# Attention heads: gate, query and key projections turned into generators interleaved with the score and value steps

A Trainium2 kernel in Tile, reviewed for correctness before it was run.

## The reference

~~~python
import jax, jax.numpy as jnp
from jax import lax
import numpy as np
D_MODEL = 2048
BATCH = 1
SEQ = 1024
DEPTH = 1
PLE_DIM = 256
ATT_HEADS = 16
ATT_HD = 64
ATT_W = ATT_HEADS * ATT_HD
ROT_DIM = ATT_HD // 4
ROPE_THETA = 500000.0
DILATION_CFG = ((128, 1), (512, 4), (2048, 16))
HG_HEADS = 8
HG_DK = 128
HG_DV = 128
HG_W = HG_HEADS * HG_DV
HG_F = HG_HEADS * HG_DK
HG_CHUNK = 64
MIX_W = ATT_W + HG_W
SPLITS = (ATT_W, ATT_W, ATT_W, ATT_W,
          HG_F, HG_F, HG_F, HG_W, HG_W)
IN_W = sum(SPLITS)
SPLIT_IDX = [int(i) for i in np.cumsum(SPLITS)[:-1]]
EPS = 1e-6
NEG = -1e30
kernel_name = 'hybrid_dilated_attn_hgrn2_parallel_block'
def rmsnorm(x, g):
    xf = x.astype(jnp.float32)
    y = xf * lax.rsqrt(jnp.mean(xf * xf, axis=-1, keepdims=True) + EPS)
    return (y * g.astype(jnp.float32)).astype(x.dtype)
def rope_partial(x, pos):
    inv = jnp.power(ROPE_THETA, -jnp.arange(0, ROT_DIM, 2, dtype=jnp.float32) / ROT_DIM)
    ang = pos.astype(jnp.float32)[..., None] * inv
    c = jnp.cos(ang)[:, :, None, :]
    s = jnp.sin(ang)[:, :, None, :]
    x1 = x[..., :ROT_DIM // 2]
    x2 = x[..., ROT_DIM // 2:ROT_DIM]
    return jnp.concatenate([x1 * c - x2 * s, x2 * c + x1 * s, x[..., ROT_DIM:]], axis=-1)
def dilated_band_attention(q, k, v, window, dilation):
    B, S, H, E = q.shape
    half = (window // 2) // dilation
    blk = half
    L = S // dilation
    nb = -(-L // blk)
    Lp = nb * blk
    def strided(t):
        t = t.reshape(B, L, dilation, H, E).transpose(0, 2, 3, 1, 4)
        return jnp.pad(t, ((0, 0), (0, 0), (0, 0), (0, Lp - L), (0, 0)))
    def neighbours(t):
        tp = jnp.pad(t, ((0, 0), (0, 0), (0, 0), (blk, blk), (0, 0)))
        parts = [tp[:, :, :, j * blk:j * blk + Lp].reshape(B, dilation, H, nb, blk, E) for j in range(3)]
        return jnp.concatenate(parts, axis=4)
    qb = strided(q).reshape(B, dilation, H, nb, blk, E)
    kb = neighbours(strided(k))
    vb = neighbours(strided(v))
    qa = jnp.arange(nb)[:, None] * blk + jnp.arange(blk)[None, :]
    ka = jnp.arange(nb)[:, None] * blk - blk + jnp.arange(3 * blk)[None, :]
    rel = ka[:, None, :] - qa[:, :, None]
    valid = (jnp.abs(rel) <= half) & (ka[:, None, :] >= 0) & (ka[:, None, :] < L)
    s = jnp.einsum('bdhnqe,bdhnke->bdhnqk', qb, kb)
    s = jnp.where(valid, s, NEG)
    m = jnp.max(s, axis=-1, keepdims=True)
    pe = jnp.exp(s - m)
    den = jnp.sum(pe, axis=-1)
    o = jnp.einsum('bdhnqk,bdhnke->bdhnqe', pe, vb) / den[..., None]
    lse = m[..., 0] + jnp.log(den)
    o = o.reshape(B, dilation, H, Lp, E)[:, :, :, :L].transpose(0, 3, 1, 2, 4).reshape(B, S, H, E)
    lse = lse.reshape(B, dilation, H, Lp)[:, :, :, :L].transpose(0, 3, 1, 2).reshape(B, S, H)
    return o, lse
def hgrn2_chunk_scan(q, k, v, g):
    B, S, H, K = q.shape
    V = v.shape[-1]
    C = HG_CHUNK
    N = S // C
    def chunks(t):
        return t.reshape(B, N, C, H, t.shape[-1]).transpose(1, 0, 3, 2, 4)
    tri = jnp.tril(jnp.ones((C, C), dtype=bool))
    def step(state, inp):
        qc, kc, vc, gc = inp
        b = jnp.cumsum(gc, axis=2)
        diff = b[:, :, :, None, :] - b[:, :, None, :, :]
        decay = jnp.exp(jnp.where(tri[:, :, None], diff, -jnp.inf))
        att = jnp.einsum('bhtk,bhsk,bhtsk->bhts', qc, kc, decay)
        o = (jnp.einsum('bhts,bhsv->bhtv', att, vc)
             + jnp.einsum('bhtk,bhkv->bhtv', qc * jnp.exp(b), state))
        b_last = b[:, :, -1:, :]
        state = (jnp.exp(b_last[:, :, 0, :])[..., None] * state
                 + jnp.einsum('bhsk,bhsv->bhkv', kc * jnp.exp(b_last - b), vc))
        return state, o
    s0 = jnp.zeros((B, H, K, V), dtype=q.dtype)
    _, o = lax.scan(step, s0, (chunks(q), chunks(k), chunks(v), chunks(g)))
    return o.transpose(1, 0, 3, 2, 4).reshape(B, S, H, V)
def hgrn2_direction(qh, vh, f_logit, lb):
    f = lb + (1.0 - lb) * jax.nn.sigmoid(f_logit)
    return hgrn2_chunk_scan(qh, 1.0 - f, vh, jnp.log(f))
def hybrid_layer(h, p_l, pos, w_in, w_out, g_pre, g_post, g_hg, lb_f, lb_b, w_pg, w_pp, g_ple):
    B, S, _ = h.shape
    f32 = jnp.float32
    u = rmsnorm(h, g_pre)
    z = u @ w_in
    aq, ak, av, ag, hq, hf_f, hf_b, hv, hg = jnp.split(z, SPLIT_IDX, axis=-1)
    def heads(t, n):
        return t.reshape(B, S, n, -1).astype(f32)
    q = rope_partial(heads(aq, ATT_HEADS), pos) * (ATT_HD ** -0.5)
    k = rope_partial(heads(ak, ATT_HEADS), pos)
    v = heads(av, ATT_HEADS)
    res = [dilated_band_attention(q, k, v, w, d) for (w, d) in DILATION_CFG]
    outs = jnp.stack([r[0] for r in res])
    lses = jnp.stack([r[1] for r in res])
    alpha = jax.nn.softmax(lses, axis=0)
    o_att = jnp.einsum('gbsh,gbshe->bshe', alpha, outs).reshape(B, S, ATT_W)
    y_att = o_att * jax.nn.silu(ag.astype(f32))
    qh = jax.nn.silu(heads(hq, HG_HEADS))
    vh = heads(hv, HG_HEADS)
    o_fw = hgrn2_direction(qh, vh, heads(hf_f, HG_HEADS), lb_f)
    o_bw = jnp.flip(hgrn2_direction(jnp.flip(qh, 1), jnp.flip(vh, 1),
                                    jnp.flip(heads(hf_b, HG_HEADS), 1), lb_b), 1)
    o_hg = rmsnorm(o_fw + o_bw, g_hg).reshape(B, S, HG_W)
    y_hg = o_hg * jax.nn.silu(hg.astype(f32))
    y = jnp.concatenate([y_att, y_hg], axis=-1).astype(h.dtype) @ w_out
    h = h + rmsnorm(y, g_post)
    gate = jax.nn.sigmoid((h @ w_pg).astype(f32))
    e = (p_l @ w_pp).astype(f32)
    h = h + rmsnorm((gate * e).astype(h.dtype), g_ple)
    return h
def setup_inputs(seed: int = 0) -> dict:
    key = jax.random.key(seed)
    ks = jax.random.split(key, 16)
    nrm = jax.random.normal
    x = nrm(ks[0], (BATCH, SEQ, D_MODEL), jnp.float32)
    p = nrm(ks[1], (DEPTH, BATCH, SEQ, PLE_DIM), jnp.float32)
    positions = (jnp.arange(SEQ, dtype=jnp.int32)[None, :]
                 + jax.random.randint(ks[2], (BATCH, 1), 0, 1024, dtype=jnp.int32))
    w_in = nrm(ks[3], (DEPTH, D_MODEL, IN_W), jnp.float32) * D_MODEL ** -0.5
    w_out = nrm(ks[4], (DEPTH, MIX_W, D_MODEL), jnp.float32) * MIX_W ** -0.5
    g_pre = 1.0 + 0.05 * nrm(ks[5], (DEPTH, D_MODEL), jnp.float32)
    g_post = 1.0 + 0.05 * nrm(ks[6], (DEPTH, D_MODEL), jnp.float32)
    g_hg = 1.0 + 0.05 * nrm(ks[7], (DEPTH, HG_DV), jnp.float32)
    lb_fwd = 0.1 * nrm(ks[8], (DEPTH + 1, HG_F), jnp.float32)
    lb_bwd = 0.1 * nrm(ks[9], (DEPTH + 1, HG_F), jnp.float32)
    w_pg = nrm(ks[10], (DEPTH, D_MODEL, D_MODEL), jnp.float32) * D_MODEL ** -0.5
    w_pp = nrm(ks[11], (DEPTH, PLE_DIM, D_MODEL), jnp.float32) * PLE_DIM ** -0.5
    g_ple = 1.0 + 0.05 * nrm(ks[12], (DEPTH, D_MODEL), jnp.float32)
    return {'x': x, 'p': p, 'positions': positions, 'w_in': w_in, 'w_out': w_out,
            'g_pre': g_pre, 'g_post': g_post, 'g_hg': g_hg, 'lb_fwd': lb_fwd, 'lb_bwd': lb_bwd,
            'w_pg': w_pg, 'w_pp': w_pp, 'g_ple': g_ple}
def reference(x, p, positions, w_in, w_out, g_pre, g_post, g_hg, lb_fwd, lb_bwd, w_pg, w_pp, g_ple):
    lb_f_all = jnp.cumsum(jax.nn.softmax(lb_fwd.astype(jnp.float32), axis=0), axis=0)
    lb_b_all = jnp.cumsum(jax.nn.softmax(lb_bwd.astype(jnp.float32), axis=0), axis=0)
    h = x
    for i in range(DEPTH):
        h = hybrid_layer(h, p[i], positions, w_in[i], w_out[i], g_pre[i], g_post[i], g_hg[i],
                         lb_f_all[i].reshape(HG_HEADS, HG_DK), lb_b_all[i].reshape(HG_HEADS, HG_DK),
                         w_pg[i], w_pp[i], g_ple[i])
    return h
_drawn_inputs = setup_inputs
def setup_inputs(seed=0):
    import zlib
    import numpy as np
    out = dict(_drawn_inputs(seed))
    spreads = {}
    factors = {'lb_fwd': 8.0, 'lb_bwd': 8.0}
    for name, (base, spread) in spreads.items():
        noise = np.random.default_rng([zlib.crc32(name.encode()), seed]).standard_normal(out[name].shape)
        drawn = base * np.exp(spread * noise) if base else spread * noise
        out[name] = __import__('jax').numpy.asarray(drawn.astype(out[name].dtype))
    for name, factor in factors.items():
        out[name] = (out[name] * factor).astype(out[name].dtype)
    return out
~~~

## The kernel before

This version passed the check below.

Parts that the change does not touch are left out, as marked.

~~~python
import math
from contextlib import ExitStack, nullcontext
import numpy as np
import concourse.bass as bass
import concourse.tile as tile
from concourse import mybir
from concourse.masks import make_identity
from concourse._compat import with_exitstack
F32 = mybir.dt.float32
F32R = mybir.dt.float32r
BF16 = mybir.dt.bfloat16
I32 = mybir.dt.int32
AF = mybir.ActivationFunctionType
ALU = mybir.AluOpType
AX = mybir.AxisListType
PSUM = bass.MemoryType.PSUM
DRAM = bass.MemoryType.DRAM
S = 1024
D = 2048
INW = 9216
KT = 16
NEG = -1e30
EPS = 1e-6
PLE = 256
NGB = 4
PRIO = 3000
# ... lines 27 to 32 left out
class Kern:
    def __init__(self, tc, ctx):
# ... lines 35 to 38 left out
        self.cp = ctx.enter_context(tc.tile_pool(name="cp", bufs=1))
        self.wp = ctx.enter_context(tc.tile_pool(name="wp", bufs=3))
        self.ps = ctx.enter_context(tc.tile_pool(name="ps", bufs=1, space=PSUM))
        self.dr = ctx.enter_context(tc.tile_pool(name="dr", bufs=1, space=DRAM))
        self.ident = self.cp.tile([128, 128], F32, name="ident")
# ... lines 44 to 49 left out
    def gb(self):
        return self.ps.tile([128, 512], F32, name="gb", tag="gb", bufs=NGB)
    def wk(self, name, shape=(128, 512)):
        return self.ps.tile(list(shape), F32, name=name, tag="wk", bufs=8 - NGB)
    def piece(self, src, shape, dst=None, prio=True, sub=None):
        nc = self.nc
        with self.tc.high_priority(offset=PRIO) if prio else nullcontext():
            raw = self.wp.tile([128] + shape, F32, name="raw", tag="raw", bufs=3)
            nc.sync.dma_start(raw, src)
            if dst is None:
                wh = self.wp.tile([128] + shape, F32R, name="wh", tag="wh", bufs=3)
                wl = self.wp.tile([128] + shape, F32R, name="wl", tag="wl", bufs=3)
                wb = self.wp.tile([128] + shape, BF16, name="wb", tag="wb", bufs=3)
# ... lines 63 to 67 left out
        return wh, wl, wb
    def group(self, *a):
        for _ in self.group_parts(*a):
            pass
    def group_parts(self, w_in, c0, sink, halves=(0, 1)):
        nc = self.nc
        pb = {hf: self.gb() for hf in halves}
# ... lines 75 to 89 left out
    def rstd(self, ss, inv_n, tag):
        nc = self.nc
        n = ss.shape[1]
        m = self.sp.tile([128, n], F32, name=tag + "m")
        r = self.sp.tile([128, n], F32, name=tag + "r")
        t = self.sp.tile([128, n], F32, name=tag + "t")
# ... lines 96 to 103 left out
    def rstd2(self, ss, inv_n, tag):
        nc = self.nc
        V = nc.vector
        n = ss.shape[1]
        m = self.sp.tile([128, n], F32, name=tag + "m")
        r = self.sp.tile([128, n], F32, name=tag + "r")
        t = self.sp.tile([128, n], F32, name=tag + "t")
# ... lines 111 to 128 left out
    def prenorm(self, x, g_pre, pool, tiles):
        nc = self.nc
        for t in tiles:
            xt = pool.tile([128, D], F32, name="xt", tag="xt", bufs=5)
            nc.sync.dma_start(xt, x[128 * t:128 * t + 128, :])
            if t == 0:
                self.gpre = pool.tile([128, D], F32, name="gpre", tag="gpre", bufs=1)
                nc.sync.dma_start(self.gpre, g_pre[0:1, :].to_broadcast([128, D]))
            jk = pool.tile([128, D], BF16, name="xj", tag="xj", bufs=1)
            ss = self.sp.tile([128, 1], F32, name="xss")
# ... lines 139 to 148 left out
    def hg_consts(self, lbs, g_hg):
        nc = self.nc
        V = nc.vector
# ... lines 152 to 160 left out
        for B in (1, 2, 4, 8):
            a = cp.tile([128, 32], I32, name=f"hgm{B}")
# ... lines 163 to 167 left out
        self.hlo = cp.tile([128, 32], I32, name="hglo")
        V.tensor_scalar(self.hlo, x, 16, None, op0=ALU.is_lt)
        self.lb = cp.tile([128, 2, 8], F32, name="lb")
        self.omlb = cp.tile([128, 2, 8], F32, name="omlb")
        for d, src in enumerate(lbs):
            t = self.sp.tile([128, 2, 8], F32, name="lbt")
            nc.scalar.dma_start(t, src.rearrange("r (h p) -> p r h", p=128))
            m = self.sp.tile([128, 8], F32, name="lbm")
# ... lines 176 to 178 left out
            e = self.sp.tile([128, 2, 8], F32, name="lbe")
# ... lines 180 to 184 left out
        self.ghg = cp.tile([128, 1], F32, name="ghg")
        nc.scalar.dma_start(self.ghg, g_hg.rearrange("o p -> p o"))
    def h2i(self, name):
        return self.sp.tile([128, 32], I32, name=name, bufs=1)
    def h2(self, name):
        return self.big.tile([128, 512], F32, name=name, tag="h2", bufs=5)
# ... lines 191 to 195 left out
    def hgrn(self, w_in, h, vsrc, yout):
        nc = self.nc
        V = nc.vector
        big = self.big
        ident = self.ident
        F2 = big.tile([128, 2, S], F32, name="F2", tag="F2", bufs=1)
        vt = big.tile([128, 8, 128], F32, name="hvt", tag="hvt", bufs=1)
# ... lines 203 to 213 left out
        q = big.tile([128, S], F32, name="hq", tag="hq", bufs=1)
        self.group(w_in, base, lambda hf, p: self.gate_evac(q[:, 512 * hf:512 * hf + 512], p))
        X = big.tile([128, S], F32, name="X", tag="X", bufs=2)
        O = big.tile([128, S], F32, name="O", tag="O", bufs=1)
        Q2 = big.tile([128, 2, S], F32, name="Q2", tag="Q2", bufs=1)
        KD = big.tile([128, S], F32, name="KD", tag="KD", bufs=1)
        TB = big.tile([128, 2032], F32, name="TB", tag="ht", bufs=1)
# ... lines 221 to 228 left out
        T = f2
        n = S
        toff = 0
        acc = big.tile([128, 8, 32], F32, name="hacc", tag="hacc", bufs=1)
# ... lines 233 to 240 left out
        B = 1
        slot = 1
        TT = lambda o, i, t: V.tensor_tensor(o, i, t, op=ALU.mult)
        while B < 128:
# ... lines 245 to 272 left out
            Xn = big.tile([128, S], F32, name="X", tag="X", bufs=2)
# ... lines 274 to 276 left out
            if B < 64:
# ... lines 278 to 283 left out
                TT(sap(o_, 2 * B, e), sap(x, 2 * B, e), sap(T, 3, [[4, n4], [0, B]]))
            else:
                e = [[2 * B, nb], [1, B]]
                nc.scalar.copy(sap(xn, B, e), sap(o_, B, e))
                TT(sap(xn, 0, e), sap(x, 0, e), sap(T, 1, [[2, nb], [0, B]]))
                TT(sap(o_, B, e), sap(x, B, e), sap(T, n, [[2, nb], [0, B]]))
            X = Xn
# ... lines 291 to 294 left out
            toff += 2 * nb
            nc.gpsimd.tensor_tensor(tn, sap(T, 0, [[n, 2], [2, nb]]), sap(T, 1, [[n, 2], [2, nb]]), op=ALU.mult)
            T = tn
            n = nb
            B *= 2
        ATT = big.tile([128, 8, 128], F32, name="ATT", tag="KD", bufs=1)
# ... lines 301 to 305 left out
        def tr(src, name, tag, eng):
            dst = big.tile([128, 8, 128], F32, name=name, tag=tag, bufs=1)
            for hf in range(2):
# ... lines 309 to 312 left out
                eng(dst[:, 4 * hf:4 * hf + 4], p)
            return dst
        kt = [tr(X, "hk0", "hq", nc.scalar.copy), None]
        kt[1] = tr(O, "hk1", "hv", V.tensor_copy)
        ST = []
        for d in range(2):
            st = big.tile([128, 8, 128], F32, name="hst", tag="X", bufs=2)
            order = list(range(7)) if d == 0 else list(range(7, 0, -1))
            prev = None
            for g in (order[:4], order[4:]):
                p = self.wk("pu", (128, 4, 128))
                for i, c in enumerate(g):
                    nc.tensor.matmul(p[:, i], kt[d][:, c], vt[:, c], start=True, stop=True)
                for i, c in enumerate(g):
                    j = c if d == 0 else c - 1
                    if prev is None:
                        V.tensor_copy(st[:, j], p[:, i])
                    else:
                        V.scalar_tensor_tensor(st[:, j], st[:, prev], T[:, d, c:c + 1], p[:, i], op0=ALU.mult, op1=ALU.add)
                    prev = j
            ST.append(st)
        gt = big.tile([128, S], F32, name="hgt", tag="gt", bufs=1)
        self.group(w_in, base + 4096, lambda hf, p: self.gate_evac(gt[:, 512 * hf:512 * hf + 512], p))
        ss = self.sp.tile([128, 8], F32, name="hss")
        po = []
# ... lines 338 to 358 left out
        def finish():
            for hf in range(2):
                p2 = self.wk("po2")
                for i in range(4):
                    nc.tensor.transpose(p2[:, 128 * i:128 * i + 128], ons[hf][:, 128 * i:128 * i + 128], ident)
                yt = self.h2("hyt")
                V.scalar_tensor_tensor(yt, p2, self.ghg, gt[:, 512 * hf:512 * hf + 512], op0=ALU.mult, op1=ALU.mult)
                nc.sync.dma_start(yout[:, 512 * hf:512 * hf + 512], yt)
        self.rest = finish
    def att_consts(self, positions):
        nc = self.nc
        V = nc.vector
# ... lines 371 to 373 left out
        def ts(name, src, s1, op0, s2=None, op1=None, dt=I32):
            t = sp.tile([128, 1], dt, name=name, bufs=1)
            V.tensor_scalar(t, src, s1, s2, op0=op0, **({} if op1 is None else {"op1": op1}))
            return t
        p_i = sp.tile([128, 1], I32, name="api", bufs=1)
        nc.gpsimd.iota(p_i, pattern=[[0, 1]], base=0, channel_multiplier=1)
        b = ts("ab", p_i, 31, ALU.bitwise_and)
        rho = ts("arho", p_i, 5, ALU.arith_shift_right)
        tl = ts("atl", b, 4, ALU.mult)
        V.tensor_tensor(tl, tl, rho, op=ALU.add)
        pf = sp.tile([128, 1], F32, name="apf", bufs=1)
        V.tensor_copy(pf, p_i)
        tf = sp.tile([128, 1], F32, name="atf", bufs=1)
        V.tensor_copy(tf, tl)
        MK = big.tile([128, 768], F32, name="amask")
        e = self.h2("ae").bitcast(I32)[:, :384]
        nc.gpsimd.iota(e, pattern=[[1, 384]], base=-128, channel_multiplier=0)
        d = self.h2("ad")[:, :384]
        V.tensor_scalar(d, e, pf, None, op0=ALU.subtract)
# ... lines 393 to 403 left out
        e2 = self.h2("ae2").bitcast(I32)[:, :384]
        nc.gpsimd.iota(e2, pattern=[[1, 384]], base=-128, channel_multiplier=0)
        m = MK[:, 384:]
        V.tensor_scalar(m, e2, tf, None, op0=ALU.subtract)
# ... lines 408 to 413 left out
        inv = sp.tile([128, 1], F32, name="ainv", bufs=1)
        V.memset(inv, 0.0)
        for j, f in enumerate(inv_freq()):
            mm = ts("am", j8, j, ALU.is_equal, dt=F32)
            V.scalar_tensor_tensor(inv, mm, float(f), inv, op0=ALU.mult, op1=ALU.add)
        rot = ts("arot", r64, 16, ALU.is_lt, dt=F32)
        nrot = ts("anrot", rot, -1.0, ALU.mult, 1.0, ALU.add, dt=F32)
        sg = ts("asg", r64, 8, ALU.is_lt, -4.0, ALU.mult, dt=F32)
        V.tensor_scalar(sg, sg, 2.0, None, op0=ALU.add)
        V.tensor_tensor(sg, sg, rot, op=ALU.mult)
        self.RC = big.tile([128, S], F32, name="acos")
        self.RS = big.tile([128, S], F32, name="asin")
        MAG = 12582912.0
        for hf in range(2):
            sl = slice(512 * hf, 512 * hf + 512)
            a = self.h2("aang")
            n = self.h2("an")
            nh = self.h2("anh")
            pi = nh.bitcast(I32)
            nc.scalar.dma_start(pi, positions[0:1, sl].to_broadcast([128, 512]))
            V.tensor_copy(a, pi)
            V.tensor_scalar(a, a, inv, None, op0=ALU.mult)
# ... lines 436 to 441 left out
            for i in range(4):
                if i < 3:
                    qu = 2.0 ** (math.floor(math.log2(rem)) - 11)
                    c = math.floor(rem / qu) * qu
                else:
                    c = rem
                rem -= c
# ... lines 449 to 451 left out
            RC = self.RC[:, sl]
            RS = self.RS[:, sl]
            nc.scalar.activation(RC, a, AF.Sin, scale=0.5)
            V.scalar_tensor_tensor(n, a, -1.0, a, op0=ALU.mult, op1=ALU.max)
            V.tensor_scalar(n, n, -0.5, math.pi / 2, op0=ALU.mult, op1=ALU.add)
            nc.scalar.activation(RS, n, AF.Sin)
            V.tensor_tensor(RS, RS, RC, op=ALU.mult)
            V.tensor_scalar(RS, RS, sg, None, op0=ALU.mult)
            V.tensor_tensor(RC, RC, RC, op=ALU.mult)
            V.tensor_scalar(RC, RC, -2.0, 1.0, op0=ALU.mult, op1=ALU.add)
            V.tensor_scalar(RC, RC, rot, nrot, op0=ALU.mult, op1=ALU.add)
        self.part = [big.tile([128, 512], F32, name=f"apart{i}") for i in range(2)]
        for t in self.part:
            nc.gpsimd.memset(t, 0.0)
        self.npart = 0
    def rope_evac(self, is_q, hf, src, fin):
        nc = self.nc
        sl = slice(512 * hf, 512 * hf + 512)
        raw = self.h2("araw")
        sc = -0.125 if is_q else 1.0
        nc.scalar.activation(raw, src, AF.Copy, scale=sc)
        pt = self.part[self.npart % 2]
        self.npart += 1
        for o in (0, 64):
            nc.sync.dma_start(pt[o:o + 8, :], raw[o + 8:o + 16, :])
            nc.sync.dma_start(pt[o + 8:o + 16, :], raw[o:o + 8, :])
        pr = self.h2("apr")
        nc.gpsimd.tensor_tensor(pr, pt, self.RS[:, sl], op=ALU.mult)
        nc.vector.tensor_tensor(raw, raw, self.RC[:, sl], op=ALU.mult)
        fin(raw, pr)
    def after(self, inst, mark):
        self.tc.add_manual_dep(inst.ins, mark.ins.name, mybir.DependencyInfo(mybir.DependencyClass.NoSync, mybir.DependencyReason.DATA),
                               reason="issue order")
    starts = [0, 128] + [128 * j - 64 for j in range(1, 8)] + [768, 896]
    @staticmethod
    def wstart(i):
        return 0 if i == 0 else (768 if i == 7 else 128 * i - 64)
    class Pair:
        def __init__(self, K, w_in, hp, vsrc, yout):
            self.K, self.w_in, self.hp, self.vsrc, self.yout = K, w_in, hp, vsrc, yout
            self.nat = (slice(0, 64), slice(64, 128))
            self.qn = {}
            self.sm = {}
            self.sg = {}
            self.fac = {}
        def keys(self):
            K, nat = self.K, self.nat
            nc = K.nc
            V = nc.vector
            self.KS = [K.big.tile([128, 2, S], BF16, name=f"ak{i}", tag=t, bufs=n)
                       for i, (t, n) in enumerate((("X", 2), ("X", 2), ("O", 1)))]
            def sink(hf, p):
                def fin(a, b):
                    sl = slice(512 * hf, 512 * hf + 512)
                    V.tensor_tensor(a, a, b, op=ALU.add)
                    for s in range(3):
                        for h in range(2):
                            n, m = nat[h], nat[1 - h]
                            kd = self.KS[s][n, h, sl]
                            if s < 2:
                                nc.scalar.copy(kd, a[n])
                                V.tensor_tensor(a[n], a[n], kd, op=ALU.subtract)
                                nc.sync.dma_start(self.KS[s][m, h, sl], kd)
                                if s == 0:
                                    nc.sync.dma_start(self.KS[2][m, h, sl], kd)
                            else:
                                V.tensor_copy(kd, a[n])
                K.rope_evac(False, hf, p, fin)
            K.group(self.w_in, 1024 + 128 * self.hp, sink)
        def queries(self):
            K = self.K
            def sink(hf, p):
                def fin(a, b):
                    self.qn[hf] = K.h2("aq")
                    K.nc.vector.tensor_tensor(self.qn[hf].rearrange("p (r i b) -> p i b r", i=4, r=4),
                                              a.rearrange("p (i b r) -> p i b r", i=4, r=4),
                                              b.rearrange("p (i b r) -> p i b r", i=4, r=4), op=ALU.add)
                K.rope_evac(True, hf, p, fin)
            K.group(self.w_in, 128 * self.hp, sink)
        def q_half(self, hf):
            K, nat = self.K, self.nat
            nc = K.nc
            V = nc.vector
            q = self.qn[hf]
            QT = K.big.tile([128, 2, 2, 512], BF16, name="aqt", tag="hv", bufs=1)
            self.QT = QT
            for c in range(2):
                cs = slice(256 * c, 256 * c + 256)
                for h in range(2):
                    n = nat[h]
# ... lines 542 to 544 left out
                t = K.big.tile([128, 2, 256], BF16, name="aq23", tag="hacc", bufs=1)
                nc.scalar.copy(t[:, 0], q[:, cs])
                V.tensor_tensor(t[:, 1], q[:, cs], t[:, 0], op=ALU.subtract)
                for h in range(2):
                    nc.sync.dma_start(QT[nat[1 - h], h, :, cs], t[nat[h]])
        def loads(self):
            K, vsrc = self.K, self.vsrc
            nc = K.nc
            self.vn = K.big.tile([128, 11, 128], F32, name="avn", tag="ht", bufs=1)
            self.vc = K.big.tile([128, 4, 2, 128], F32, name="avc", tag="hvt", bufs=1)
            for k in range(2):
                nc.sync.dma_start(self.vc[:, :, k], vsrc[512 * k:512 * k + 512, :].rearrange("(p r) e -> p r e", r=4))
            for i0, n in ((0, 2), (2, 7), (9, 2)):
                t0 = K.starts[i0]
                nc.sync.dma_start(self.vn[:, i0:i0 + n], vsrc[t0:t0 + 128 * n, :].rearrange("(c p) e -> p c e", p=128))
            self.yt = K.big.tile([128, S], F32, name="ayt", tag="gt", bufs=1)
        def scores(self, hf):
            K, KS, QT = self.K, self.KS, self.QT
            nc = K.nc
            V = nc.vector
            sm = [K.big.tile([128, 2, 4, 256], F32, name=f"asm{h}", tag=("F2", "Q2")[h], bufs=1) for h in range(2)]
            own = K.sp.tile([128, 2, 2, 2, 4], F32, name="aown", bufs=1)
            oth = K.sp.tile([128, 2, 2, 2, 4], F32, name="aoth", bufs=1)
            for loc, i in ((0, 0), (0, 1), (1, 0), (0, 2), (1, 1), (0, 3), (1, 2), (1, 3)):
                w0 = K.wstart(4 * hf + i)
                sc = K.wk("asc")
                if loc:
                    ql = K.big.tile([128, 4, 4, 32], BF16, name="aql", tag="aql", bufs=3)
                    src = QT.rearrange("p h s (r i b) -> p (h s) r i b", i=4, r=4)[:, :, :, i]
                    (nc.gpsimd.tensor_copy if i % 2 else nc.scalar.copy)(ql, src)
                for h in range(2):
                    for s, sq in ((0, 0), (1, 0), (2, 1)):
                        if loc:
                            st = ql[:, 2 * h + sq].rearrange("p r b -> p (r b)")
                            mv = KS[s][:, h, w0:w0 + 256]
                        else:
                            st = QT[:, h, sq, 128 * i:128 * i + 128]
                            mv = KS[s][:, h, i::4]
                        nc.tensor.matmul(sc[:, 256 * h:256 * h + 256], st, mv, start=(h == 0 and s == 0),
                                         stop=(s == 2), skip_group_check=True)
                ms = 384 + (w0 - 128 * (4 * hf + i) + 128) if loc else 128 - 128 * hf
                for h in range(2):
                    d = sm[h][:, loc, i]
                    V.tensor_tensor_reduce(out=d, in0=sc[:, 256 * h:256 * h + 256], in1=K.MK[:, ms:ms + 256], scale=1.0,
                                           scalar=3.0e38, op0=ALU.add, op1=ALU.min, accum_out=own[:, 0, loc, h, i:i + 1])
                    nc.scalar.activation(d, d, AF.Exp, scale=-1.0, bias=own[:, 0, loc, h, i:i + 1],
                                         accum_out=own[:, 1, loc, h, i:i + 1])
            for x in range(4):
                for y in range(4):
                    o = oth[32 * x:32 * x + 32].rearrange("p s l h i -> p (s l h) i")[:, :, y]
                    w = own[32 * y:32 * y + 32].rearrange("p s l h i -> p (s l h) i")[:, :, x]
                    V.tensor_copy(o, w)
            m = K.sp.tile([128, 2, 2, 4], F32, name="afm", bufs=1)
            e = K.sp.tile([128, 2, 2, 2, 4], F32, name="afe", bufs=1)
            for l in range(2):
                V.tensor_tensor(m[:, l], own[:, 0, l], oth[:, 0, 1 - l], op=ALU.min)
                V.tensor_tensor(e[:, 1, l], m[:, l], oth[:, 0, 1 - l], op=ALU.subtract)
# ... lines 602 to 611 left out
        def values(self, hf):
            K, vn, vc, yt = self.K, self.vn, self.vc, self.yt
            nc = K.nc
            V = nc.vector
            sm, f = self.sm.pop(hf), self.fac.pop(hf)
            o = K.wk("ao")
            ov = o.rearrange("p (i r b) -> p i r b", i=4, r=4)
            steps = [(l, i) for i in range(4) for l in range(2)]
            pt = {}
            def turn(n):
                l, i = steps[n]
                p = K.wk("apt", (128, 2, 2, 128))
                for h in range(2):
                    d = sm[h][:, l, i]
                    V.tensor_scalar(d, d, f[:, l, h, i:i + 1], None, op0=ALU.mult)
                    for c in range(2):
                        nc.tensor.transpose(p[:, h, c], d[:, 128 * c:128 * c + 128], K.ident)
                if n % 2 == 0:
                    pt[n // 2] = K.big.tile([128, 2, 2, 2, 128], F32, name="aPT", tag=("KD", "hq")[n // 2 % 2], bufs=1)
                (nc.scalar.copy if n % 2 else V.tensor_copy)(pt[n // 2][:, n % 2], p)
            def use(n):
                l, i = steps[n]
                P = pt[n // 2][:, n % 2]
                for c in range(2):
                    for h in range(2):
                        hs = slice(64 * h, 64 * h + 64)
                        if l:
                            t = K.starts.index(K.wstart(4 * hf + i) + 128 * c)
                            nc.tensor.matmul(o[hs, 128 * i:128 * i + 128], vn[:, t, hs], P[:, h, c],
                                             start=False, stop=(n == 7 and c == 1), skip_group_check=True)
                        else:
                            nc.tensor.matmul(ov[hs, :, i, :], vc[:, i, c, hs], P[:, h, c].rearrange("p (i b) -> p i b", i=4),
                                             start=(n == 0 and c == 0), stop=False, skip_group_check=True)
            for n in range(10):
                if n < 8:
                    turn(n)
                if n >= 2:
                    use(n - 2)
            nc.scalar.copy(yt[:, 512 * hf:512 * hf + 512].rearrange("p (i b r) -> p i r b", i=4, r=4), ov)
            sl = slice(512 * hf, 512 * hf + 512)
            sg = self.sg.pop(hf)
            nc.gpsimd.tensor_tensor(sg, sg, yt[:, sl], op=ALU.mult)
            nc.sync.dma_start(self.yout[:, sl], sg)
        def gate(self, half):
            K = self.K
            def sink(hf, p):
                sg = K.h2("sg")
                self.sg[hf] = sg
                K.nc.scalar.activation(sg, p, AF.Sigmoid)
                K.nc.vector.tensor_tensor(sg, p, sg, op=ALU.mult)
            K.group(self.w_in, 3072 + 128 * self.hp, sink, (half,))
@with_exitstack
def tile_hybrid(ctx, tc, x, p, positions, w_in, w_out, g_pre, g_post, g_hg, lb_fwd, lb_bwd, w_pg, w_pp, g_ple, out):
    nc = tc.nc
    K = Kern(tc, ctx)
    x2 = x[0]
    out2 = out[0]
    w_in = w_in[0]
    w_out = w_out[0]
    w_pg = w_pg[0]
    w_pp = w_pp[0]
    pin = p[0, 0]
    yD = [K.dr.tile([128, S], F32, name=f"yD{i}") for i in range(16)]
    hD = K.dr.tile([4, 128, D], F32, name="hD")
    up = ctx.enter_context(tc.tile_pool(name="up", bufs=1))
    K.sp = ctx.enter_context(tc.tile_pool(name="sp", bufs=4))
    def halves(name):
        return ([up.tile([128, KT, 512], F32R, name=f"{name}h{i}", tag=f"h{i}") for i in range(2)],
                [up.tile([128, KT, 512], BF16, name=f"{name}l{i}", tag=f"l{i}") for i in range(2)])
    K.uh, K.ul = halves("u")
    V = nc.vector
    vD = [K.dr.tile([S, 512], F32, name=f"vD{i}") for i in range(4)]
    def v_group(cg, toks, pool):
        c0 = (2048, 2560, 7168, 7680)[cg]
        pb = {t: (K.gb() if t < NGB else K.wk("vb")) for t in toks}
        for k in range(KT):
            wh, wl, wb = K.piece(w_in[128 * k:128 * k + 128, c0:c0 + 512], [512], prio=False,
                                 sub=V if len(toks) == 2 and k % 2 else None)
            for t in toks:
                hi = K.uh[t // 4][:, k, 128 * (t % 4):128 * (t % 4) + 128]
# ... lines 692 to 696 left out
        for t in toks:
            vo = pool.tile([128, 512], F32, name="vo", tag="vo", bufs=3)
            (nc.scalar.copy if t % 2 else V.tensor_copy)(vo, pb[t])
            nc.sync.dma_start(vD[cg][128 * t:128 * t + 128, :], vo)
    with tc.tile_pool(name="p0", bufs=1) as p0:
        warm = K.sp.tile([128, 1], F32, name="warm", bufs=1)
# ... lines 703 to 713 left out
            v_group(cg, tuple(range(8)), p0)
    with tc.tile_pool(name="big", bufs=1) as big:
        K.big = big
        for h in range(8):
            K.hgrn(w_in, h, vD[2 + h // 4][:, 128 * (h % 4):128 * (h % 4) + 128], yD[8 + h])
            if h == 0:
                with tc.issue_after(late[0].ins), tc.issue_after(late[1].ins):
                    K.att_consts(positions)
        heads = [K.Pair(K, w_in, hp, vD[hp // 4][:, 128 * (hp % 4):128 * (hp % 4) + 128], yD[hp]) for hp in range(8)]
        heads[0].keys()
        K.flush()
        heads[0].queries()
        for n, a in enumerate(heads):
            a.loads()
            a.q_half(0)
            a.scores(0)
            a.gate(0)
            a.values(0)
            a.q_half(1)
            a.scores(1)
            if n < 7:
                heads[n + 1].keys()
                heads[n + 1].queries()
            a.gate(1)
            a.values(1)
    fin = ctx.enter_context(tc.tile_pool(name="fin", bufs=1))
    Y = [fin.tile([128, 4, D], F32, name=f"Y{i}", tag=f"Y{i}") for i in range(2)]
    yss = [fin.tile([128, 4, 4], F32, name=f"yss{i}") for i in range(2)]
    gss = [fin.tile([128, 4, 4], F32, name=f"gss{i}") for i in range(2)]
    korder = list(range(8, 16)) + list(range(8))
    def s2(name):
        return fin.tile([128, 512], F32, name=name, tag="s2", bufs=3)
    def g2(src, cs):
        t = fin.tile([128, 512], F32, name="g2", tag="g2", bufs=2)
        nc.sync.dma_start(t, src[0:1, cs].to_broadcast([128, 512]))
        return t
    def chunk(q):
        return slice(512 * q, 512 * q + 512)
    def half_tiles(name, hf):
        return (up.tile([128, KT, 512], F32R, name=f"{name}h{hf}", tag=f"h{hf}"),
                up.tile([128, KT, 512], BF16, name=f"{name}l{hf}", tag=f"l{hf}"))
    yT = [half_tiles("y", hf) for hf in range(2)]
    def y_load(hf, k):
        hi, lo = yT[hf]
        with tc.high_priority(offset=PRIO):
            raw = K.wp.tile([128, 512], F32, name="raw", tag="raw", bufs=3)
            nc.sync.dma_start(raw, yD[k][:, chunk(hf)])
            nc.scalar.copy(hi[:, k], raw)
            V.tensor_tensor(lo[:, k], raw, f32(hi[:, k]), op=ALU.subtract)
    def gemm(w, act, order, c0, sink, tail, bank, pre=None, get=None):
        toks = range(4)
        hi, lo = act
# ... lines 766 to 772 left out
        def low(t, k, pc, last):
            nc.tensor.matmul(pb[t], lo[:, k, 128 * t:128 * t + 128], pc[2], start=False, stop=last)
        for j, k in enumerate(order):
            if pre:
                pre(j, k)
            pc = K.piece(w[128 * k:128 * k + 128, c0:c0 + 512], [512], get(j) if get else None)
            if j < n - tail:
                for t in toks:
                    high(t, k, pc, j == 0)
                for t in toks:
                    low(t, k, pc, False)
            else:
                pcs.append((k, pc))
        for t in toks:
            for i, (k, pc) in enumerate(pcs):
                high(t, k, pc, n == tail and i == 0)
            for i, (k, pc) in enumerate(pcs):
                low(t, k, pc, i == len(pcs) - 1)
            sink(t, pb[t])
    def junk_square(src, acc):
        jk = fin.tile([128, 512], BF16, name="jk", tag="jk", bufs=1)
        nc.scalar.activation(jk, src, AF.Square, accum_out=acc)
    def y_phase(hf, hook):
        for cg in range(4):
            def sink(t, p):
                dst = Y[hf][:, t, chunk(cg)]
                V.tensor_copy(dst, p)
                junk_square(dst, yss[hf][:, t, cg:cg + 1])
            gemm(w_out, yT[hf], korder, 512 * cg, sink, 1, K.gb, lambda j, k: hook(cg, j, k))
    def h_rstd(hf):
        ss = K.sp.tile([128, 4], F32, name="yst")
        V.tensor_reduce(ss, yss[hf], axis=AX.X, op=ALU.add)
        return K.rstd2(ss, 1.0 / D, "y")
    gpc = {}
    pend = []
    def h_unit(hf, u, r):
        mark = None
        new = None
        if u < 16:
            q, t = divmod(u, 4)
            cs = chunk(q)
            if t == 0:
                gpc[0] = g2(g_post, cs)
            yt = Y[hf][:, t, cs]
            xt = s2("xr")
            r0 = 512 * hf + 128 * t
            tc.keep_in_program_order(nc.sync.dma_start(xt, x2[r0:r0 + 128, cs]))
            V.scalar_tensor_tensor(yt, yt, r[:, t:t + 1], gpc[0], op0=ALU.mult, op1=ALU.mult)
            mark = nc.gpsimd.tensor_tensor(yt, yt, xt, op=ALU.add)
            if hf == 0:
                nc.scalar.dma_start(hD[t, :, cs], yt)
            new = (q, t, yt)
        if pend:
            q, t, yt = pend.pop()
            pp = K.wk("hp", (128, 4, 128))
            for k in range(4):
                tr = nc.tensor.transpose(pp[:, k], yt[:, 128 * k:128 * k + 128], K.ident)
                if k == 0 and mark is not None:
                    K.after(tr, mark)
            ts = slice(128 * t, 128 * t + 128)
            hi, lo = hT[hf]
            K.split_evac(hi[:, 4 * q:4 * q + 4, ts], lo[:, 4 * q:4 * q + 4, ts], pp)
# ... lines 835 to 837 left out
    def e_load(hf, dst):
        tc.keep_in_program_order(nc.sync.dma_start(dst, pin[512 * hf:512 * hf + 512, :].rearrange("(t p) c -> p t c", p=128)))
        eT[hf] = (dst, fin.tile([128, 2, 512], F32R, name="eh", tag="eh"), fin.tile([128, 2, 512], BF16, name="el", tag="el"))
    def e_unit(hf, t):
# ... lines 842 to 846 left out
    def e_phase(hf, G, cg):
        def sink(t, p):
            (V.tensor_copy if t % 2 else nc.scalar.copy)(G[:, t, chunk(cg)], p)
        gemm(w_pp, eT[hf][1:], [0, 1], 512 * cg, sink, 1, lambda: K.wk("pe"))
    def g_phase(hf, G, hook, fin_t=None, get=None, tail=1):
        for cg in range(4):
# ... lines 853 to 856 left out
            gq = g2(g_ple, cs)
            def sink(t, p):
                gt = G[:, t, cs]
                sg = s2("sg")
                a = nc.scalar.activation(sg, p, AF.Sigmoid)
                b = V.tensor_tensor(gt, sg, gt, op=ALU.mult)
                junk_square(gt, gss[hf][:, t, cg:cg + 1])
                nc.gpsimd.tensor_tensor(gt, gt, gq, op=ALU.mult)
                if cg == 3 and fin_t:
                    if t:
                        fin_t(t - 1, a, b)
                    if t == 3:
                        fin_t(t)
            gemm(w_pg, hT[hf], list(range(16)), 512 * cg, sink, tail if cg == 3 else 1, K.gb,
                 lambda j, k: hook(cg, j), get if cg == 3 else None)
    YL = [*range(6, 47, 3), 46, 47]
    def yhook0(cg, j, k):
        if cg == 0:
            y_load(0, k)
        else:
            n = 16 * (cg - 1) + j
            if n in YL:
# ... lines 879 to 882 left out
    def every3(f, ext={}, off=0):
        def hook(cg, j, k=None):
# ... lines 885 to 887 left out
            if n in ext:
                ext[n]()
        return hook
    def e_hooks(hf, dst, n0, n1):
        ext = {n1 + t: (lambda t=t: e_unit(hf, t)) for t in range(4)}
        ext[n0] = lambda: e_load(hf, dst)
        return ext
    y_phase(1, every3(lambda u: h_unit(0, u, r0_), e_hooks(0, Y[1][:, :, 1536:1792], 16, 52)))
    hT[1] = half_tiles("t", 1)
# ... lines 897 to 900 left out
    gs = K.sp.tile([128, 4], F32, name="gst4")
    V.tensor_reduce(gs, gss[0], axis=AX.X, op=ALU.add)
    rg = K.rstd2(gs, 1.0 / D, "y")
    G1 = up.tile([128, 4, D], F32, name="G1", tag="h0")
    def final0(u):
        if u > 15:
            return
        t, q = divmod(u, 4)
        qs = chunk(q)
        ht = s2("hr")
        tc.keep_in_program_order(nc.sync.dma_start(ht, hD[t, :, qs]))
        V.scalar_tensor_tensor(G0[:, t, qs], G0[:, t, qs], rg[:, t:t + 1], ht, op0=ALU.mult, op1=ALU.add)
        nc.scalar.dma_start(out2[128 * t:128 * t + 128, qs], G0[:, t, qs])
    wx = fin.tile([128, 2, 8, 512], F32R, name="wx", tag="Y0")
    wxb = up.tile([128, 8, 512], BF16, name="wxb", tag="l0")
    def getx(j):
        return (wx[:, 0, j - 8], wx[:, 1, j - 8], wxb[:, j - 8]) if j >= 8 else None
    def fin1(t, a=None, b=None):
        ss = K.sp.tile([128, 1], F32, name="gst")
# ... lines 920 to 922 left out
        for q in range(4):
            qs = chunk(q)
            gt = G1[:, t, qs]
            if q < 3:
                i = V.scalar_tensor_tensor(gt, gt, r, Y[1][:, t, qs], op0=ALU.mult, op1=ALU.add)
                if b is not None and q > 0:
                    K.after(i, b)
            else:
                i = nc.scalar.activation(gt, gt, AF.Copy, scale=r)
                if a is not None:
                    K.after(i, a)
                nc.gpsimd.tensor_tensor(gt, gt, Y[1][:, t, qs], op=ALU.add)
            nc.sync.dma_start(out2[r0:r0 + 128, qs], gt)
    g_phase(1, G1, every3(final0), fin1, getx, 8)
_INS = ['x', 'p', 'positions', 'w_in', 'w_out', 'g_pre', 'g_post', 'g_hg', 'lb_fwd', 'lb_bwd', 'w_pg', 'w_pp', 'g_ple']
_OUTS = [((1, 1024, 2048), 'float32')]
def kernel(**inputs):
# ... lines 940 to 946 left out
    for name in _INS:
        a = _np.ascontiguousarray(inputs[name])
        arrays[f"in_{name}_dram"] = a
        args.append(nc.dram_tensor(f"in_{name}_dram", a.shape, _mybir.dt.from_np(a.dtype), kind="ExternalInput").ap())
    for i, (shape, dtype) in enumerate(_OUTS):
        dt = _mybir.dt.from_np(_np.dtype(dtype))
        args.append(nc.dram_tensor(f"out_{i}_dram", shape, dt, kind="ExternalOutput").ap())
# ... lines 954 to 956 left out
    got = tuple(r.results[0][f"out_{i}_dram"] for i in range(len(_OUTS)))
    return got[0]
~~~

## The change

The change keeps the tensor engine fed during the softmax work of each attention head. The projections for the gate, the next head's queries and the next head's keys become generators, and `scores` advances one of them after every second block. The silu gate is now projected once per head for both halves, and its sink also multiplies by the attention output and stores the result. Half of the probability rescaling moves from the vector engine to the scalar engine.

~~~diff
--- before.py
+++ after.py
@@ -491,9 +491,8 @@
             self.K, self.w_in, self.hp, self.vsrc, self.yout = K, w_in, hp, vsrc, yout
             self.nat = (slice(0, 64), slice(64, 128))
             self.qn = {}
             self.sm = {}
-            self.sg = {}
             self.fac = {}
         def keys(self):
             K, nat = self.K, self.nat
             nc = K.nc
@@ -516,9 +515,9 @@
                                     nc.sync.dma_start(self.KS[2][m, h, sl], kd)
                             else:
                                 V.tensor_copy(kd, a[n])
                 K.rope_evac(False, hf, p, fin)
-            K.group(self.w_in, 1024 + 128 * self.hp, sink)
+            return K.group_parts(self.w_in, 1024 + 128 * self.hp, sink)
         def queries(self):
             K = self.K
             def sink(hf, p):
                 def fin(a, b):
@@ -526,9 +525,9 @@
                     K.nc.vector.tensor_tensor(self.qn[hf].rearrange("p (r i b) -> p i b r", i=4, r=4),
                                               a.rearrange("p (i b r) -> p i b r", i=4, r=4),
                                               b.rearrange("p (i b r) -> p i b r", i=4, r=4), op=ALU.add)
                 K.rope_evac(True, hf, p, fin)
-            K.group(self.w_in, 128 * self.hp, sink)
+            return K.group_parts(self.w_in, 128 * self.hp, sink)
         def q_half(self, hf):
             K, nat = self.K, self.nat
             nc = K.nc
             V = nc.vector
@@ -557,16 +556,16 @@
             for i0, n in ((0, 2), (2, 7), (9, 2)):
                 t0 = K.starts[i0]
                 nc.sync.dma_start(self.vn[:, i0:i0 + n], vsrc[t0:t0 + 128 * n, :].rearrange("(c p) e -> p c e", p=128))
             self.yt = K.big.tile([128, S], F32, name="ayt", tag="gt", bufs=1)
-        def scores(self, hf):
+        def scores(self, hf, fill):
             K, KS, QT = self.K, self.KS, self.QT
             nc = K.nc
             V = nc.vector
             sm = [K.big.tile([128, 2, 4, 256], F32, name=f"asm{h}", tag=("F2", "Q2")[h], bufs=1) for h in range(2)]
             own = K.sp.tile([128, 2, 2, 2, 4], F32, name="aown", bufs=1)
             oth = K.sp.tile([128, 2, 2, 2, 4], F32, name="aoth", bufs=1)
-            for loc, i in ((0, 0), (0, 1), (1, 0), (0, 2), (1, 1), (0, 3), (1, 2), (1, 3)):
+            for u, (loc, i) in enumerate(((0, 0), (0, 1), (1, 0), (0, 2), (1, 1), (0, 3), (1, 2), (1, 3))):
                 w0 = K.wstart(4 * hf + i)
                 sc = K.wk("asc")
                 if loc:
                     ql = K.big.tile([128, 4, 4, 32], BF16, name="aql", tag="aql", bufs=3)
@@ -588,8 +587,10 @@
                     V.tensor_tensor_reduce(out=d, in0=sc[:, 256 * h:256 * h + 256], in1=K.MK[:, ms:ms + 256], scale=1.0,
                                            scalar=3.0e38, op0=ALU.add, op1=ALU.min, accum_out=own[:, 0, loc, h, i:i + 1])
                     nc.scalar.activation(d, d, AF.Exp, scale=-1.0, bias=own[:, 0, loc, h, i:i + 1],
                                          accum_out=own[:, 1, loc, h, i:i + 1])
+                if u % 2:
+                    next(fill, None)
             for x in range(4):
                 for y in range(4):
                     o = oth[32 * x:32 * x + 32].rearrange("p s l h i -> p (s l h) i")[:, :, y]
                     w = own[32 * y:32 * y + 32].rearrange("p s l h i -> p (s l h) i")[:, :, x]
@@ -622,9 +623,12 @@
                 l, i = steps[n]
                 p = K.wk("apt", (128, 2, 2, 128))
                 for h in range(2):
                     d = sm[h][:, l, i]
-                    V.tensor_scalar(d, d, f[:, l, h, i:i + 1], None, op0=ALU.mult)
+                    if h:
+                        nc.scalar.activation(d, d, AF.Copy, scale=f[:, l, h, i:i + 1])
+                    else:
+                        V.tensor_scalar(d, d, f[:, l, h, i:i + 1], None, op0=ALU.mult)
                     for c in range(2):
                         nc.tensor.transpose(p[:, h, c], d[:, 128 * c:128 * c + 128], K.ident)
                 if n % 2 == 0:
                     pt[n // 2] = K.big.tile([128, 2, 2, 2, 128], F32, name="aPT", tag=("KD", "hq")[n // 2 % 2], bufs=1)
@@ -647,20 +651,19 @@
                     turn(n)
                 if n >= 2:
                     use(n - 2)
             nc.scalar.copy(yt[:, 512 * hf:512 * hf + 512].rearrange("p (i b r) -> p i r b", i=4, r=4), ov)
-            sl = slice(512 * hf, 512 * hf + 512)
-            sg = self.sg.pop(hf)
-            nc.gpsimd.tensor_tensor(sg, sg, yt[:, sl], op=ALU.mult)
-            nc.sync.dma_start(self.yout[:, sl], sg)
-        def gate(self, half):
+        def gate(self):
             K = self.K
+            nc = K.nc
             def sink(hf, p):
+                sl = slice(512 * hf, 512 * hf + 512)
                 sg = K.h2("sg")
-                self.sg[hf] = sg
-                K.nc.scalar.activation(sg, p, AF.Sigmoid)
-                K.nc.vector.tensor_tensor(sg, p, sg, op=ALU.mult)
-            K.group(self.w_in, 3072 + 128 * self.hp, sink, (half,))
+                nc.scalar.activation(sg, p, AF.Sigmoid)
+                nc.vector.tensor_tensor(sg, p, sg, op=ALU.mult)
+                nc.gpsimd.tensor_tensor(sg, sg, self.yt[:, sl], op=ALU.mult)
+                nc.sync.dma_start(self.yout[:, sl], sg)
+            return K.group_parts(self.w_in, 3072 + 128 * self.hp, sink)
 @with_exitstack
 def tile_hybrid(ctx, tc, x, p, positions, w_in, w_out, g_pre, g_post, g_hg, lb_fwd, lb_bwd, w_pg, w_pp, g_ple, out):
     nc = tc.nc
     K = Kern(tc, ctx)
@@ -719,24 +722,37 @@
             if h == 0:
                 with tc.issue_after(late[0].ins), tc.issue_after(late[1].ins):
                     K.att_consts(positions)
         heads = [K.Pair(K, w_in, hp, vD[hp // 4][:, 128 * (hp % 4):128 * (hp % 4) + 128], yD[hp]) for hp in range(8)]
-        heads[0].keys()
+        def run(parts, n=8):
+            for _ in range(n):
+                next(parts, None)
+        run(heads[0].queries(), 9)
         K.flush()
-        heads[0].queries()
+        run(heads[0].keys(), 9)
+        heads[0].q_half(0)
         for n, a in enumerate(heads):
+            b = heads[n + 1] if n < 7 else None
             a.loads()
-            a.q_half(0)
-            a.scores(0)
-            a.gate(0)
+            g = a.gate()
+            if n == 0:
+                run(g, 4)
+            a.scores(0, g)
+            bq = b.queries() if b else iter(())
+            run(bq, 4)
+            if n == 7:
+                run(g, 2)
+            a.q_half(1)
             a.values(0)
-            a.q_half(1)
-            a.scores(1)
-            if n < 7:
-                heads[n + 1].keys()
-                heads[n + 1].queries()
-            a.gate(1)
+            a.scores(1, bq if b else g)
+            run(bq)
+            if b:
+                if n:
+                    run(g, 2)
+                run(b.keys(), 9)
+                b.q_half(0)
             a.values(1)
+            run(g)
     fin = ctx.enter_context(tc.tile_pool(name="fin", bufs=1))
     Y = [fin.tile([128, 4, D], F32, name=f"Y{i}", tag=f"Y{i}") for i in range(2)]
     yss = [fin.tile([128, 4, 4], F32, name=f"yss{i}") for i in range(2)]
     gss = [fin.tile([128, 4, 4], F32, name=f"gss{i}") for i in range(2)]
~~~

## The check

The check is the build for the chip, then a run in the instruction-level simulator with its race detector on. The run must end, and the outputs must be finite and agree with the reference within bounds. The ways it can end:

A. it passes
B. a data race: two accesses to the same memory (SBUF, PSUM or DRAM) that nothing orders, a PSUM bank conflict among them
C. a semaphore race: a wait that different increments can meet, or an increment or clear that is not ordered with a wait and can change what the wait sees
D. deadlock or hang: instructions wait on each other for ever, whether the build finds the cycle, the simulator stops, or the run times out
E. NaN or inf turns up in an output or on the way
F. wrong values: finite, but they differ from the reference by more than the check allows
G. a read of memory that was never written or still holds another tile's data, or an access out of bounds
H. the build refuses the kernel: no space, an operand or instruction that the hardware rules do not allow, or a check of the builder such as low-precision accumulation
I. the chip stops the program with an error

## The review, before the run

**Generator length.** The body of `group_parts` is partly hidden, but the driver bounds it. `run(heads[0].queries(), 9)` and `run(b.keys(), 9)` discard their generators, so nine `next` calls must already have run both sinks. The default `n=8` and the `run(bq)` after eight calls fit eight work parts, with the sinks on the ninth call.

**Gate sink against `yt` (least trusted).** The sink now holds `nc.gpsimd.tensor_tensor(sg, sg, self.yt[:, sl], op=ALU.mult)`. For each half it must be traced after `values(hf)`, whose `nc.scalar.copy(yt[:, 512 * hf:...` is the only writer. Tile derives dependencies from program order, so a read traced before its write gets no wait on it. Calls on `g` before `values(1)`:
- n = 0: `run(g, 4)` plus four fills in `scores(0, g)` is 8. The sinks wait for the final `run(g)`. Safe, with no margin.
- n = 1..6: four fills plus `run(g, 2)` is 6. The final `run(g)` finishes after `values(1)`. Safe.
- n = 7: four fills, then `if n == 7: run(g, 2)` makes 6. Then `a.scores(1, bq if b else g)` passes `g`, because `b` is None, and fills at u = 1, 3, 5, 7 make 10.

Ten exceeds nine. The ninth call falls at u = 5 of `scores(1)`, before `a.values(1)`, and runs both sinks.

Half 0 is fine because `values(0)` has been traced. Half 1 reads `yt[:, 512:1024]` of head 7's tile, which nothing has written. The tile is `tag="gt", bufs=1` and took its slot at the half-0 write, so those bytes still belong to head 6's `ayt`. The simulator refuses such a read. Without that refusal, half 1 of `yD[7]` would be head 6's attention output times head 7's gate. The last `run(g)` is then a no-op and repairs nothing. `values(1)` comes after the read as an ordered write-after-read, so this is not a race.

**PSUM `gb`, four slots.** `g` holds two. `bq` holds two until `run(bq)`, and `keys` then takes those two. The peak is four, and every release precedes the next demand in code. The PSUM page of the Trainium skill ties accumulation bits to bank and quadrant, so open groups in separate banks do not disturb one another.

**`wk`.** The fills use `gb` only, so score and value use of `wk` is unchanged.

**`h2`, five slots.** Inside the loop, the query sinks peak at first `q`, `raw`, `pr` and second `q`. `qn[1]` is released by `q_half(1)` before the next queries sink. Before the loop, queries now precede `K.flush()`. Even if the hidden `ons` tiles use `h2`, their transposes need only `wk` and can be scheduled early, so no cycle forms.

**`QT`, `KS`, `sm`.** `q_half(1)` follows `scores(0)`. `b.keys()` and `b.q_half(0)` follow `scores(1)`. `values(0)` precedes the reuse of `sm` in `scores(1)`. All are in order.

**`keys()` allocation.** The `KS` list is built when `keys()` is called and its writes occur in the sink, after the old head's last score read.

**Scalar rescaling.** `nc.scalar.activation(d, d, AF.Copy, scale=f[...])` takes a `[128, 1]` scale, a form `fin1` appears to use already with `scale=r`. The ScalarE page allows a per-partition pointer scale with fp32 arithmetic. In place is fine and the numerics are equivalent.

**Rope buffers.** `self.part` still alternates, rows outside the rotated ones stay zero, and Tile tracks each use.

**Space.** No new tags, and no tile grows.

Chances: A 3%, B 1%, C 0.5%, D 2%, E 1%, F 5%, G 86%, H 1%, I 0.5%.

Forecast: G

## The result

The version read memory that it had not written, or went out of bounds.

~~~text
RuntimeError: Attempt to read data for sbuf tensor ayt_18330 (id: 2083) accessed memory that's potentially conflicting with
  - ayt_17343 (line 559, id: 1983)
~~~

## The repair

A later version passed the same check. Against the failing version:

~~~diff
--- before.py
+++ after.py
@@ -1,11 +1,12 @@
 import math
 from contextlib import ExitStack, nullcontext
+from itertools import islice
 import numpy as np
 import concourse.bass as bass
 import concourse.tile as tile
 from concourse import mybir
 from concourse.masks import make_identity
 from concourse._compat import with_exitstack
 F32 = mybir.dt.float32
 F32R = mybir.dt.float32r
 BF16 = mybir.dt.bfloat16
@@ -737,19 +738,19 @@
             if n == 0:
                 run(g, 4)
             a.scores(0, g)
             bq = b.queries() if b else iter(())
             run(bq, 4)
             if n == 7:
                 run(g, 2)
             a.q_half(1)
             a.values(0)
-            a.scores(1, bq if b else g)
+            a.scores(1, bq if b else islice(g, 2))
             run(bq)
             if b:
                 if n:
                     run(g, 2)
                 run(b.keys(), 9)
                 b.q_half(0)
             a.values(1)
             run(g)
     fin = ctx.enter_context(tc.tile_pool(name="fin", bufs=1))
~~~

## Which parts matter

Each of these was run through the same check:

- only the part of the repair at lines 3 to 3 (from `import numpy as np`) of the failing version: read memory that it had not written, or went out of bounds, as before

## Why

**The fault.** The gate sink of the failing version reads `self.yt[:, sl]`:

`nc.gpsimd.tensor_tensor(sg, sg, self.yt[:, sl], op=ALU.mult)`

The only writer of that half is the copy at the end of `values(hf)`:

`nc.scalar.copy(yt[:, 512 * hf:512 * hf + 512]...`

The sink for half 1 must therefore be traced after `values(1)`. When it runs depends on how often the generator `g` has been advanced.

**Which call runs the sinks.** The loop in `group_parts` is left out, but the other code and the message fix the number.
- `run(heads[0].queries(), 9)` drops its generator, and `q_half(0)` then needs `self.qn[0]`. The sinks have run by the ninth call.
- Head 0 makes eight calls on `g` before `values(0)`: `run(g, 4)` and four fills. If the eighth ran the sinks, head 0 would read its `ayt` before any write to it, with `hgt` as the last user of the `gt` slot and no earlier `ayt`. The message names two `ayt` tiles, and the repaired version passes with those eight calls unchanged.

So the sinks run on the ninth call.

**The count for the last head.** For n = 7, `a.scores(0, g)` makes calls 1 to 4 and `if n == 7: run(g, 2)` makes calls 5 and 6. `values(0)` is then traced. `b` is None, so `a.scores(1, bq if b else g)` passes `g` again. Its fills at u = 1, 3, 5 and 7 are calls 7 to 10. Call 9, at u = 5, runs both sinks before `a.values(1)`.

The read of half 0 follows its write. The read of half 1 has no earlier write in head 7's tile. `ayt` has `tag="gt", bufs=1`, so both tiles share one slot, and those bytes still belong to the previous `ayt`. The message says this: a read for `ayt_18330` meets `ayt_17343` from line 559, the allocation of `self.yt`. For heads 1 to 6 only six calls come before `values(1)`, so they are safe.

The message names neither the head nor the half. Both come from the counts above.

**The repair.** The line that removes the fault is `a.scores(1, bq if b else islice(g, 2))`. `islice` lets two items through and takes no third, so the later `next(fill, None)` calls return None and leave `g` alone. Head 7 stands at eight calls when `scores(1)` ends. The final `run(g)` makes the ninth after `values(1)`.

The read then has a traced writer, and Tile orders the two. This cures the fault, since the multiply now takes head 7's own result, and the repaired version passed the whole check.

`from itertools import islice` only supplies the name. Run alone, it failed as before. The changed call without the import was not run; the name would be undefined.

The part run bears out that the call is what matters. The moved `queries` and `keys`, the scalar-engine rescale in `turn` and the removal of `self.sg` stay in the version that passed, so none of them alone causes this failure.

## On a chip

Yes, by the code: nothing would refuse the read, so columns 512 to 1023 of `yD[7]` would hold head 7's gate times the previous head's attention output, which is finite but wrong. The write in `values(1)` comes later in code order and would not mend it. This rests on the code and the single `gt` slot; no chip run is shown.

## The review in hindsight

The review named the fault, the place and the letter. The deciding step was the tally per head for n = 7: "fills at u = 1, 3, 5, 7 make 10", set against sinks on the ninth call and against the writer in `values(1)`. It then used `tag="gt", bufs=1` to see that the stale bytes belong to head 6's `ayt`, which fits the two `ayt` tiles in the message.

One step was thinner than it reads. Dropping a generator after nine calls proves only that the sinks have run by then. That eight calls do not run them was taken from how the driver's numbers "fit", and the verdict "Safe, with no margin" for n = 0 rests on it. The message supports it afterwards, because head 0 would have failed first, with no earlier `ayt` to name. The chosen letter would have been the same either way.

## What to carry to other kernels

When straight-line work becomes a generator that other steps advance, count the calls for each loop trip and find the call on which its final sink runs. Check that every tile the sink reads has been written earlier in code order, because Tile cannot order a read after a write that is traced later. Count the first and last trips separately: here the middle heads were safe, and the last one passed its own generator where the others passed the next head's. When the number of calls is the contract, cap it where the generator is handed over, as `islice(g, 2)` does.
